# A change to a kernel

A Trainium2 kernel in Tile. Each change is traced through the code before it is run; then its result is given, and at the end why.

## The inputs

From the reference program:

~~~python
D_MODEL = 1024
BATCH = 1
SEQ = 1024
DEPTH = 1
GRID_W = 64
CTX_LEN = 256
D_MIX = D_MODEL
ML_HEADS = 4
ML_HEAD_DIM = 128
ML_WIDTH = ML_HEADS * ML_HEAD_DIM
HG_HEADS = 4
HG_HEAD_DIM = 128
HG_WIDTH = HG_HEADS * HG_HEAD_DIM
ML_COLS = 4 * ML_WIDTH + 4 * ML_HEADS
HG_COLS = 5 * HG_WIDTH
IN_COLS = ML_COLS + HG_COLS
CONV_W = 3
D_FF = 2816
ML_CHUNK = 64
HG_CHUNK = 32
N_MOD = 6
EPS = 1e-6
kernel_name = "hybrid_mlstm_hgrn2_convffn_prefix_block"
F32 = jnp.float32
_drawn_inputs = setup_inputs
def setup_inputs(seed: int = 0) -> dict:
    key = jax.random.key(seed)
    ks = jax.random.split(key, 24)
    nrm = lambda k, shape, s: jax.random.normal(k, shape, F32) * s
    L, D = DEPTH, D_MODEL
    gate_b = jnp.concatenate([
        nrm(ks[8], (L, ML_HEADS), 0.1),
        jnp.linspace(3.0, 6.0, ML_HEADS, dtype=F32)[None] + nrm(ks[9], (L, ML_HEADS), 0.1),
        nrm(ks[10], (L, ML_HEADS), 0.1),
        jnp.linspace(3.0, 6.0, ML_HEADS, dtype=F32)[None] + nrm(ks[11], (L, ML_HEADS), 0.1)], axis=-1)
    return {
        "x": nrm(ks[0], (BATCH, SEQ, D), 1.0),
        "c": nrm(ks[1], (BATCH, D), 1.0),
        "ctx": nrm(ks[2], (BATCH, CTX_LEN, D), 1.0),
        "c_ctx": nrm(ks[3], (D,), 1.0),
        "w_mod": nrm(ks[4], (L, D, N_MOD * D), D ** -0.5),
        "b_mod": nrm(ks[5], (L, N_MOD * D), 0.02),
        "norm1_w": 1.0 + nrm(ks[6], (L, D), 0.05),
        "w_in": nrm(ks[7], (L, D, IN_COLS), D ** -0.5),
        "mlstm_gate_b": gate_b,
        "mlstm_conv_w": nrm(ks[12], (L, CONV_W, CONV_W, 2 * ML_WIDTH), 1.0 / CONV_W),
        "mlstm_norm_w": 1.0 + nrm(ks[13], (L, ML_WIDTH), 0.05),
        "hgrn_lb_logits": nrm(ks[14], (2, L + 1, HG_WIDTH), 0.1),
        "hgrn_norm_w": 1.0 + nrm(ks[15], (L, HG_WIDTH), 0.05),
        "w_out": nrm(ks[16], (L, D_MIX, D), D_MIX ** -0.5),
        "norm2_w": 1.0 + nrm(ks[17], (L, D), 0.05),
        "w_up": nrm(ks[18], (L, D, 2 * D_FF), D ** -0.5),
        "ffn_conv_w": nrm(ks[19], (L, CONV_W, CONV_W, 2 * D_FF), 1.0 / CONV_W),
        "w_down": nrm(ks[20], (L, D_FF, D), D_FF ** -0.5),
        "final_norm_w": 1.0 + nrm(ks[21], (D,), 0.05),
    }
def setup_inputs(seed=0):
    import zlib
    import numpy as np
    out = dict(_drawn_inputs(seed))
    spreads = {}
    factors = {'ctx': 3.131,
     'norm1_w': 2.676,
     'mlstm_norm_w': 13.486,
     'hgrn_lb_logits': 8.0,
     'hgrn_norm_w': 3.017,
     'norm2_w': 4.051}
    for name, (base, spread) in spreads.items():
        noise = np.random.default_rng([zlib.crc32(name.encode()), seed]).standard_normal(out[name].shape)
        drawn = base * np.exp(spread * noise) if base else spread * noise
        out[name] = __import__('jax').numpy.asarray(drawn.astype(out[name].dtype))
    for name, factor in factors.items():
        out[name] = (out[name] * factor).astype(out[name].dtype)
    return out
~~~

## The kernel

This version passes the check below. Parts that the changes do not touch are left out, as marked.

~~~python
import itertools
import math
from contextlib import ExitStack
import concourse.bass as bass
import concourse.tile as tile
from concourse import bass_utils, mybir
from concourse._compat import with_exitstack
F32 = mybir.dt.float32
F32R = mybir.dt.float32r
I32 = mybir.dt.int32
AF = mybir.ActivationFunctionType
ALU = mybir.AluOpType
PSUM = bass.MemoryType.PSUM
DRAM = bass.MemoryType.DRAM
P = 128
D = 1024
KD = D // P
T = 1024
TC = 256
TA = T + TC
NCX = TC // P
NLT = T // P
# ... lines 23 to 28 left out
EPS = 1e-6
# ... lines 30 to 70 left out
def kernel_body(ctx: ExitStack, tc: tile.TileContext, A: dict, out: bass.AP):
    nc = tc.nc
    ms_cm = tc.manual_schedule(engines={mybir.EngineType.PE})
    ms_cm.__enter__()
    V, S, G, PE, SY = nc.vector, nc.scalar, nc.gpsimd, nc.tensor, nc.sync
# ... lines 76 to 83 left out
    def take(units, n):
        for _ in range(n):
            next(units, None)
# ... lines 87 to 92 left out
    SY.dma_start(out=cst, in_=A["cst"])
# ... lines 94 to 104 left out
    neghalf = cst[:, P + 89:P + 96]
# ... lines 106 to 110 left out
    scd = dp.tile([1, D], F32, name="scd")
    x1d = [dp.tile([P, D], F32, name=f"x1d{i}") for i in range(NLT)]
    def split_weights(src, eng=None, big=None):
        st = wp.tile([P, 8 * P], F32, name="wst", bufs=3)
        SY.dma_start(out=st, in_=src)
        halves = []
        for i in range(2):
# ... lines 118 to 122 left out
            halves.append((wh, wl))
        return halves
    hp_cm = pool("h", side="left")
    hp = hp_cm.__enter__()
# ... lines 127 to 139 left out
    vp = vp_cm.__enter__()
# ... lines 141 to 149 left out
    act_cm = tc.manual_schedule(engines={mybir.EngineType.Activation, mybir.EngineType.SP, mybir.EngineType.DVE,
                                         mybir.EngineType.Pool})
    act_cm.__enter__()
# ... lines 153 to 155 left out
    SY.dma_start(out=crow, in_=A["crow"])
    sel = sp.tile([P, 2], F32, name="sel")
    SY.dma_start(out=sel, in_=A["lmask0"][:, 0:2])
# ... lines 159 to 161 left out
    scb = [vp.tile([P, D], F32, name="scl"), sp.tile([P, D], F32, name="scb")]
    xk = [hp.tile([P, TA], F32, name=f"x{k}", tag=f"hl{k + 1}")[:, TC:TA] for k in range(KD - 1)]
    xk.append(stage("x7", 0))
# ... lines 165 to 173 left out
    for k in range(KD):
        SY.dma_start(out=xk[k], in_=A["xcT"][k * P:(k + 1) * P, TC:TA])
    for k in range(KD):
        for g, gs in enumerate(x7g):
            if k == 0:
                S.activation(ssq[g], xk[k][:, gs], AF.Square)
            elif k == KD - 1 or g == 0:
                w_ = gs if k == KD - 1 else slice(0, T)
                n_ = w_.stop - w_.start
                sq = sp2.tile([P, T], F32, name="sq", tag="ld", bufs=8)
                S.activation(sq[:, 0:n_], xk[k][:, w_], AF.Square)
            if k:
                V.tensor_tensor(ssq[g], ssq[g], sq[:, 0:512] if k == KD - 1 else sq[:, gs], op=ALU.add)
# ... lines 187 to 191 left out
    V.tensor_scalar(b1, bmod[:, 8:16], 1.0, None, op0=ALU.add)
    def row_rstd(src, m):
# ... lines 194 to 198 left out
        V.tensor_scalar(ms[:, 0:m], ss[:, 0:m], 1.0 / D, EPS, op0=ALU.mult, op1=ALU.add)
        G.tensor_tensor(rr[:, 0:m], ms[:, 0:m], neghalf[:, 0:m], op=ALU.pow)
# ... lines 201 to 210 left out
    def sh_load(k):
        modw["h", k] = sp2.tile([P, KD, P], F32, name="wsh", tag="ld", bufs=8)
        SY.dma_start(out=modw["h", k], in_=A["wsh"][k].rearrange("p (a c) -> p a c", a=KD))
    def sc_load(k):
        modw["c", k] = sp2.tile([P, D], F32, name="wsc", bufs=8)
        SY.dma_start(out=modw["c", k], in_=A["wsc"][D + k * P:D + (k + 1) * P, :])
# ... lines 217 to 226 left out
    def mod_out(k):
        V.tensor_scalar(modc[k][0], modw["p", k][:, P:P + 2], bmod[:, k:k + 1], None, op0=ALU.add)
    def mod_scale(k, j):
        aj = modc[k][1][:, j:j + 1]
        w = modw["c", k]
        V.scalar_tensor_tensor(w if j else stage("junk", 2), w, 1.0, scb[j], op0=ALU.mult, op1=ALU.mult, accum_out=aj)
        V.tensor_scalar(aj, aj, b1[:, k:k + 1], n1w[:, k:k + 1], op0=ALU.add, op1=ALU.mult)
# ... lines 234 to 242 left out
    def h_hi(k, j):
# ... lines 244 to 248 left out
        S.activation(hi, x_, AF.Identity, bias=sh[:, j:j + 1], scale=a1[:, j:j + 1])
        S.activation(x_, x_, AF.Identity, bias=sh[:, j:j + 1], scale=a1[:, j:j + 1])
    def h_lo(k, j):
# ... lines 252 to 255 left out
        if j == 0:
            V.scalar_tensor_tensor(lo, x_, modc[k][0][:, 0:1], raw(hi), op0=ALU.add, op1=ALU.subtract)
        else:
            V.tensor_tensor(lo, x_, raw(hi), op=ALU.subtract)
    def ctx_load():
        xc = [stage(f"xc{i}", 4 - i).rearrange("p (k t) -> p k t", k=4) for i in range(2)]
        cx["x"] = [xc[k // 4][:, k % 4, :] for k in range(KD)]
        for i in range(2):
            SY.dma_start(out=xc[i], in_=A["xcT"][4 * i * P:4 * (i + 1) * P, 0:TC].rearrange("(k p) t -> p k t", p=P))
    def ctx_square():
        cx["s"] = sp.tile([P, TC], F32, name="ssqc")
        for k in range(KD):
            x_ = cx["x"][k]
            if k == 0:
                S.activation(cx["s"], x_, AF.Square)
            else:
                sq = sp2.tile([P, TC], F32, name="sqc")
                S.activation(sq, x_, AF.Square)
                V.tensor_tensor(cx["s"], cx["s"], sq, op=ALU.add)
            yield
    def w_load(src, u):
        st = wp.tile([P, 8 * P], F32, name="wst", bufs=3)
        SY.dma_start(out=st, in_=src[u])
        return st
    def w_split(st, eng):
        hs_ = []
        for i in range(2):
# ... lines 283 to 287 left out
            hs_.append((wh, wl))
# ... lines 289 to 299 left out
    def mod2_tile(i, st=False, sc=None):
        w = sp2.tile([P, D], F32, name="wsc", bufs=8) if st else wp.tile([P, D], F32, name="wst", bufs=3)
        SY.dma_start(out=w, in_=A["wmod2"][i * P:(i + 1) * P, :])
        with tc.high_priority(offset=-HPM):
            V.scalar_tensor_tensor(w, w, 1.0, scb[0] if sc is None else sc, op0=ALU.mult, op1=ALU.mult,
                                     accum_out=mod2[:, i:i + 1])
# ... lines 306 to 308 left out
    lord = [(f, k) for f, k in zip(LOADS[::2], map(int, LOADS[1::2]))]
    def load(*upto):
        while lord:
            f, k = lord.pop(0)
            if f == "w":
                wvs.append(w_load(wv, k))
# ... lines 315 to 339 left out
    SY.dma_start(out=wgr, in_=A["wgt"].rearrange("p (a c) -> p a c", a=KD))
# ... lines 341 to 347 left out
    po = dict(zip(LAT0, [pls[0][:, 0:512], pls[0][:, 512:1024], pls[1][:, 0:512], pls[1][:, 512:1024], pc_tile("pv2")]))
    csq = ctx_square()
    order = [*range(KD // 2, KD), *range(KD // 2)]
    for k in range(KD):
# ... lines 352 to 364 left out
        if k == KD - 2:
            take(csq, NC0)
    load("w", 3)
    SY.dma_start(out=scd, in_=scb[0][0:1, :])
# ... lines 369 to 372 left out
    take(csq, KD - NC0)
    split(G)
    pls = [pl_tile("pv0"), pl_tile("pv1")]
    po = dict(zip([*LAT1, *CTX], [pls[0][:, 0:512], pls[0][:, 512:1024], pc_tile("pv2"), pls[1][:, 0:512], pls[1][:, 512:1024]]))
# ... lines 377 to 381 left out
    for k in range(KD):
# ... lines 383 to 391 left out
        mod_scale(order[k], 1)
# ... lines 393 to 395 left out
        if k in CTXH:
            h_ctx(order[4 * CTXH.index(k):4 * CTXH.index(k) + 4])
# ... lines 398 to 413 left out
    for i, k in enumerate(order):
# ... lines 415 to 419 left out
        if i == 3:
            wvs.append(w_load(A["wvhg"], 0))
# ... lines 422 to 434 left out
    act_cm.__exit__(None, None, None)
    act_cm = tc.manual_schedule(engines={mybir.EngineType.Activation})
    act_cm.__enter__()
# ... lines 438 to 441 left out
    def inproj_mm(halves, pl, pc):
        outs = [(pl[0], TC, TC + 512), (pl[1], TC + 512, TA)]
        if pc is not None:
            outs.append((pc, 0, TC))
        for k in range(KD):
# ... lines 447 to 452 left out
            yield
    TT = list(range(NCX, NCH)) + list(range(NCX))
    def mod2_finish():
        V.tensor_tensor(mod2, mod2, bmod[:, 16:48], op=ALU.add)
        V.scalar_tensor_tensor(a2, a2, 1.0, n2w, op0=ALU.add, op1=ALU.mult)
# ... lines 458 to 464 left out
    def tok_round(src, rnd, eng=None, mods=None, alt=False, nxt=None):
        po = list(two(pl_tile("pv0")))
# ... lines 467 to 472 left out
        for u in range(4):
            halves = nxt
            for kk in range(2):
                k = 2 * u + kk
                wh, wl = halves[kk]
                for i in range(5):
# ... lines 479 to 483 left out
                    yield
# ... lines 485 to 496 left out
    def filler(units, flips, slots):
        acc = [0.0, 0]
        def fill(n):
            acc[0] += n
            acc[1] += 1
            if flips is not None and acc[1] in slots:
                next(flips, None)
            while acc[0] >= 1.0:
                next(units, None)
                acc[0] -= 1.0
        return fill
    def zz_units(h, halves=None):
        st = {}
        nxt = [halves or split_weights(A["wcm"][CMO["zf"] + h], V)]
        def units():
            pc = pc_tile(f"pc{h}")
            for j, kind in enumerate(("zf", "zb")):
# ... lines 514 to 517 left out
                for k, _u in enumerate(inproj_mm(hv_, two(pl), pcs)):
                    if k == 1 and j == 0:
                        nxt.append(split_weights(A["wcm"][CMO["zb"] + h], V))
                    yield
# ... lines 522 to 526 left out
    hv = hv_cm.__enter__()
    vhg = [hv.tile([P, 512], F32, name=f"vhg{t}") for t in range(NCH)]
    def head_norm(hs, g, work, eng):
        s8 = work.tile([P, NLT], F32, name="s8", tag="s8")
        r8 = work.tile([P, NLT], F32, name="r8", tag="r8")
        g4 = slice(4 * g, 4 * g + 4)
        for c in range(4 * g, 4 * g + 4):
            sq = work.tile([P, P], F32, name="junk", tag="junk")
            S.activation(sq, hs[:, c, :], AF.Square, accum_out=s8[:, c:c + 1])
        V.tensor_scalar(s8[:, g4], s8[:, g4], 1.0 / P, EPS, op0=ALU.mult, op1=ALU.add)
        G.tensor_tensor(r8[:, g4], s8[:, g4], neghalf[:, 0:4], op=ALU.pow)
        eng.tensor_tensor(hs[:, g4, :], hs[:, g4, :], r8[:, g4].unsqueeze(2).to_broadcast([P, 4, P]), op=ALU.mult)
    def head_flip(hs, g, nwcol, mo, gated):
# ... lines 540 to 545 left out
        else:
            S.activation(mo[:, gs], pt, AF.Copy, scale=nwcol)
# ... lines 548 to 550 left out
    def lower_bounds():
        SY.dma_start(out=lbl, in_=A["lbl"].rearrange("p (a b c) -> p a b c", a=2, b=2))
        V.tensor_tensor(lbm, lbl[:, :, 0, :], lbl[:, :, 1, :], op=ALU.max)
        V.tensor_tensor(lbl, lbl, lbm.unsqueeze(2).to_broadcast([P, 2, 2, H]), op=ALU.subtract)
        S.activation(lbl, lbl, AF.Exp)
        V.tensor_tensor(lbm, lbl[:, :, 0, :], lbl[:, :, 1, :], op=ALU.add)
        V.reciprocal(lbm, lbm)
        V.tensor_tensor(lb, lbl[:, :, 0, :], lbm, op=ALU.mult)
        V.tensor_scalar(lbm, lb, -1.0, 1.0, op0=ALU.mult, op1=ALU.add)
    with ExitStack() as es:
# ... lines 561 to 564 left out
        SY.dma_start(out=mmask, in_=A["mmask"].rearrange("p (a b) -> p a b", a=2))
        convw = ml.tile([P, 8, 9], F32, name="convw")
        SY.dma_start(out=convw, in_=A["mlcw"].rearrange("p (a b) -> p a b", a=8))
        pass
        tasks = []
        acc = [0.0, 0.0]
        def work(n):
            acc[1] += n
            while acc[1] >= 1.0 and tasks:
                try:
                    next(tasks[0])
                    acc[1] -= 1.0
                except StopIteration:
                    tasks.pop(0)
            if not tasks:
                acc[1] = 0.0
# ... lines 581 to 590 left out
        orders = [list(range(NCH)), [1, 0] + list(range(NCH - 1, 1, -1))]
        def gate_math(units):
# ... lines 593 to 595 left out
            SY.dma_start(out=trif, in_=A["tri"].rearrange("p (a b) -> p a b", a=2))
# ... lines 597 to 599 left out
            V.tensor_tensor(g03, g03, gk3[:, :, 0:16], op=ALU.add)
# ... lines 601 to 609 left out
            S.activation(Fa, Fa, AF.Exp, scale=-1.0)
# ... lines 611 to 614 left out
            take(units, GF[1])
# ... lines 616 to 623 left out
            take(units, GF[2])
# ... lines 625 to 636 left out
            take(units, GF[3])
# ... lines 638 to 641 left out
            for step in range(NCH):
                for d in range(2):
# ... lines 644 to 646 left out
                    V.tensor_tensor(MN[:, d, c, :], MN[:, d, c, :], BL[:, d, c, :], op=ALU.add)
# ... lines 648 to 651 left out
            take(units, GF[4])
# ... lines 653 to 657 left out
            SY.dma_start(out=gd, in_=cm)
            take(units, GF[5])
            gtp = sc_tile("gtp")
            PE.matmul(gtp[:, 0:P], cm, ident, start=True, stop=True)
            V.tensor_tensor(flat(EM), B, gtp[:, 0:P], op=ALU.add)
            S.activation(flat(EM), flat(EM), AF.Exp, scale=-1.0)
            V.tensor_scalar(flat(EM), flat(EM), 1.0 / QS, None, op0=ALU.mult)
            for d in range(2):
                cs = slice(0, NCH)
                V.tensor_tensor(BL[:, d, cs], BL[:, d, cs], MN[:, d, cs], op=ALU.subtract)
                V.tensor_tensor(WS[:, d, cs], U[:, d, cs], BL[:, d, cs], op=ALU.add)
                V.tensor_tensor(DEC[:, d, cs], M[:, d, cs], BL[:, d, cs], op=ALU.add)
# ... lines 670 to 672 left out
        def conv_img(acc, src, wcol, kset=None):
            a3 = acc.rearrange("p (r c) -> p r c", c=GW)
            s3 = src.rearrange("p (r c) -> p r c", c=GW)
            S.activation(acc, src, AF.Copy, scale=wcol(4))
            yield
            for dy in (0, -1, 1):
                for dx in (-1, 0, 1):
                    if dy == 0 and dx == 0:
                        continue
                    if (dy, dx) != (0, -1):
                        yield
                    r0, r1 = max(0, -dy), GH - max(0, dy)
                    c0, c1 = max(0, -dx), GW - max(0, dx)
                    V.scalar_tensor_tensor(
                        a3[:, r0:r1, c0:c1], s3[:, r0 + dy:r1 + dy, c0 + dx:c1 + dx],
                        wcol((dy + 1) * 3 + dx + 1), a3[:, r0:r1, c0:c1], op0=ALU.mult, op1=ALU.add)
        def conv_row(acc, src, n, wcol):
            S.activation(acc, src, AF.Copy, scale=wcol(4))
            V.scalar_tensor_tensor(acc[:, 1:n], src[:, 0:n - 1], wcol(3), acc[:, 1:n], op0=ALU.mult, op1=ALU.add)
            V.scalar_tensor_tensor(acc[:, 0:n - 1], src[:, 1:n], wcol(5), acc[:, 0:n - 1], op0=ALU.mult, op1=ALU.add)
        def ml_units(h):
# ... lines 694 to 701 left out
            def units():
                for j, (kind, with_ctx) in enumerate(specs):
# ... lines 704 to 706 left out
                    for k, _u in enumerate(inproj_mm(halves, two(pl), pc)):
                        if k == 1 and j < 2:
                            nxt.append(sp_(j + 1))
                        if k == KD - 1:
# ... lines 711 to 713 left out
                            else:
                                tasks.append(t_)
                        yield
            return units(), st
        def ml_k(h, pl, pc, st):
# ... lines 719 to 721 left out
            yield from conv_img(kt[:, TC:TA], pl, wk)
            conv_row(kt[:, 0:TC], pc, TC, wk)
            yield
# ... lines 725 to 730 left out
            yield
        def ml_q(h, pl, pc, st):
# ... lines 733 to 735 left out
            yield from conv_img(qt, pl, wq)
            sq = ml4.tile([P, T], F32, name="msq", tag="w4")
            S.activation(sq, qt, AF.Sigmoid)
            G.tensor_tensor(qt, qt, sq, op=ALU.mult)
            yield
        def ml_o(h, pl, pc, st):
# ... lines 742 to 744 left out
            yield
        def ml_prep(h, qt):
            Wt = []
            Qs = []
            for d in range(2):
                g4 = ml4.tile([P, NLT, P], F32, name="g4", tag="w4")
                SY.dma_start(out=g4, in_=gdv[h, d * 16 + NCX:d * 16 + NCH, :].partition_broadcast(P))
                w4 = ml4.tile([P, NLT, P], F32, name="w4t", tag="w4")
                V.tensor_tensor(w4, g4, mmask[:, d, :].unsqueeze(1).to_broadcast([P, NLT, P]), op=ALU.max)
                for c in range(NLT):
                    S.activation(w4[:, c, :], w4[:, c, :], AF.Exp, scale=-1.0, bias=U[:, d, NCX + c, h:h + 1])
                G.tensor_tensor(g4, g4, M[:, d, NCX:NCH, h:h + 1].to_broadcast([P, NLT, P]), op=ALU.subtract)
                S.activation(g4, g4, AF.Exp, scale=-1.0)
                V.tensor_tensor(g4, g4, qt.rearrange("p (c t) -> p c t", c=NLT), op=ALU.mult)
                Wt.append(w4)
                Qs.append(g4)
            return Wt, Qs
        def ml_scan(h, cur, fill, rate, pre):
# ... lines 763 to 775 left out
            def update_(d, Cst, c, first, eng=None):
# ... lines 777 to 783 left out
                else:
                    V.scalar_tensor_tensor(Cn, Cst, DEC[:, d, c, h:h + 1], st[:, 0:P + 1], op0=ALU.mult, op1=ALU.add)
                return Cn
            def lead(d):
                Cs = []
                for i in range(NCX + 1):
                    Cs.append(update(d, Cs[-1] if Cs else None, orders[d][i], i == 0, V if LE[d] == "V" else G))
# ... lines 791 to 793 left out
            with tc.high_priority(offset=HPP):
                Wt, Qs = pre or ml_prep(h, qt)
# ... lines 796 to 806 left out
            hs = ml4.tile([P, NLT, P], F32, name="hs", tag="w4")
            for d in range(2):
                order = orders[d]
                Cs = lead(1) if d else Cs0
                lat = order[NCX:]
                groups = [lat[0:3], lat[3:6], lat[6:8]]
                for grp in groups:
# ... lines 814 to 817 left out
                    for c in grp:
                        j = c - lo
                        i = order.index(c)
                        PE.matmul(ndv[:, j, :], Wt[d][:, c - NCX, :], vml[c][:, h, :], start=True, stop=False)
                        PE.matmul(ndv[:, j, :], Qs[d][:, c - NCX, :], Cs[i - 1], start=False, stop=True)
                        if i + 1 < NCH - 1:
                            Cs.append(update(d, Cs[-1], order[i + 1], False))
                        fill(rate)
                    hpc = tc.high_priority(offset=HPD)
                    hpc.__enter__()
# ... lines 828 to 836 left out
                    else:
                        for j in range(n):
                            V.scalar_tensor_tensor(hs[:, l0 + j, :], ndv[:, j, 0:P], dn[:, j, :], hs[:, l0 + j, :],
                                                   op0=ALU.mult, op1=ALU.add)
                    hpc.__exit__(None, None, None)
# ... lines 842 to 844 left out
        def ml_flip(h, hs, sg):
            for g in range(2):
                head_flip(hs, g, mlnw[:, h:h + 1], sg, True)
                yield
            SY.dma_start(out=mixd[h], in_=sg)
        units, cur = ml_units(0)
        def busy(units, n):
            for j, _u in enumerate(units):
# ... lines 853 to 855 left out
                yield
        units = itertools.chain(vhg_round(0, nxt), busy(units, 3))
        gate_math(units)
        act_cm.__exit__(None, None, None)
        run(units)
        rnd1 = busy(vhg_round(1), 0.5)
        take(rnd1, 36)
        work(1000)
        pre = ml_prep(0, cur["q"])
        run(rnd1)
        flips = None
        for h in range(H):
# ... lines 868 to 876 left out
            hs_ = ml_scan(h, cur, fill, RL if last else (R0 if h == 0 else R1), pre)
            pre = None
# ... lines 879 to 890 left out
    vp_cm.__exit__(None, None, None)
    sgp_cm = pool("sg", bufs=3, side="right")
    sgp = sgp_cm.__enter__()
    with ExitStack() as es:
# ... lines 895 to 901 left out
        SY.dma_start(out=lmask, in_=A["lmask"].rearrange("p (a b) -> p a b", a=5))
        lmask0 = hg.tile([P, 32], F32, name="lmask0")
        SY.dma_start(out=lmask0, in_=A["lmask0"])
        def q_evac(st, pls):
            QQ = hg2.tile([P, 2, T], F32, name="QQ")
# ... lines 907 to 911 left out
        def q_units(h, st, after):
            halves = split_weights(A["wcm"][CMO["hq"] + h], V)
            def units():
                pl = two(pl_tile(f"pl_hq{h}"))
                for k, _u in enumerate(inproj_mm(halves, pl, None)):
# ... lines 917 to 920 left out
                    yield
            return units()
        def hg_units(h):
            st = {}
            hold = []
            qu = q_units(h, st, lambda: hold.append(split_weights(A["wcm"][CMO["zf"] + h], V)))
            def units():
                yield from qu
                zu, zst = zz_units(h, hold[0])
                st.update(zst)
                for _u in zu:
                    st.update(zst)
                    yield
            return units(), st
        def hg_gates(h, st, KK, FF, d):
            for X, sgn in ((FF, 1.0), (KK, -1.0)):
                for (c0, c1, src) in ((0, TC, st[d][0]), (TC, TA, st[d][1])):
                    S.activation(X[:, d, c0:c1], src, AF.Sigmoid, scale=sgn)
                if sgn > 0:
                    G.tensor_scalar(X[:, d, :], X[:, d, :], lbm[:, d, h:h + 1], lb[:, d, h:h + 1], op0=ALU.mult, op1=ALU.add)
# ... lines 941 to 944 left out
        def qview(QQ, ci, o, n, Bl):
            return bass.AP(QQ.tensor, QQ.offset + ci * P + o,
                           [list(QQ.ap[0]), [2 * Bl, n // (2 * Bl)], [T + Bl, 2], [1, Bl]])
        lefts = []
        def hg_scan(h, KK, FF, QQ, fill, RT, done):
            Ad = hg.tile([P, NLT, HB], F32, name="Ad")
            Tps = [None, None]
            for l in range(-1, NLEV):
                Bl = 1 << max(l, 0)
                for g in range(2):
# ... lines 955 to 957 left out
                    if l < 5:
                        ks = slice(TC + g * 512, TC + (g + 1) * 512)
                        X = hg2.tile([P, 512], F32, name="X")
                        if l < 0:
                            V.tensor_tensor(X, KK[:, 0, ks], KK[:, 1, ks], op=ALU.add)
                        else:
                            src = bass.AP(KK.tensor, KK.offset + TC + g * 512,
                                          [list(KK.ap[0]), [2 * Bl, 512 // (2 * Bl)], [TA + Bl, 2], [1, Bl]])
# ... lines 966 to 1000 left out
                    kv = bass.AP(KK.tensor, KK.offset + c0, [list(KK.ap[0]), [TA + Bl, 2], [2 * Bl, nk], [1, Bl]])
                    tk = bass.AP(FF.tensor, FF.offset + c0 + Bl, [list(FF.ap[0]), [TA - Bl, 2], [2 * Bl, nk], [0, Bl]])
                    V.tensor_tensor(kv, kv, tk, op=ALU.mult)
                    nq = 512 // (2 * Bl)
                    for d in range(2):
                        qv = bass.AP(QQ.tensor, QQ.offset + (1 - d) * T + g * 512 + (1 - d) * Bl,
                                     [list(QQ.ap[0]), [2 * Bl, nq], [1, Bl]])
                        tq = bass.AP(FF.tensor, FF.offset + d * TA + TC + g * 512 + d * Bl,
                                     [list(FF.ap[0]), [2 * Bl, nq], [0, Bl]])
# ... lines 1010 to 1015 left out
            At = hg.tile([P, NLT, P], F32, name="At")
# ... lines 1017 to 1021 left out
            SS = hg.tile([P, 2, NLT, P], F32, name="SS")
            vs = slice(h * P, (h + 1) * P)
            prev = [None, None]
            orders = [list(range(NCH)), [1, 0] + list(range(NCH - 1, 1, -1))]
            for g in range(3):
                idx = list(range(4 * g, min(4 * g + 4, NCH - 1)))
                n = len(idx)
                KTs = []
                for d in range(2):
# ... lines 1031 to 1037 left out
                    KTs.append(KT)
# ... lines 1039 to 1042 left out
                for d in range(2):
# ... lines 1044 to 1048 left out
                    hpc.__enter__()
                    for jj, i in enumerate(idx):
# ... lines 1051 to 1055 left out
                        else:
                            V.scalar_tensor_tensor(dst, prev[d], tot[:, d, c:c + 1], sj, op0=ALU.mult, op1=ALU.add)
                        prev[d] = dst
                    hpc.__exit__(None, None, None)
            return At, SS
        def hg_out(h, QQ, At, SS, mid=iter(())):
            vs = slice(h * P, (h + 1) * P)
            hs = hg.tile([P, NLT, P], F32, name="hs")
# ... lines 1064 to 1076 left out
        def hg_flip(h, hs):
            mo = hg.tile([P, T], F32, name="mo", tag="At")
            for g in range(2):
                head_flip(hs, g, hgnw[:, h:h + 1], mo, False)
                yield
            SY.dma_start(out=mixd[4 + h], in_=mo)
        def gate_units(h, sg):
            halves = split_weights(A["wcm"][CMO["hg"] + h], V)
            pl = pl_tile(f"pl_hg{h}")
            for k, _u in enumerate(inproj_mm(halves, two(pl), None)):
# ... lines 1087 to 1089 left out
                yield
# ... lines 1091 to 1093 left out
        SY.dma_start(out=sc2, in_=scd.partition_broadcast(P))
        def with_mods(units, steps):
            for j, _u in enumerate(units):
# ... lines 1097 to 1099 left out
                yield
        hs = None
        for h in range(H):
# ... lines 1103 to 1108 left out
            QQ = stt["q"]
# ... lines 1110 to 1112 left out
            else:
# ... lines 1114 to 1116 left out
                for i in range(H):
                    sgs.append(sgp.tile([P, T], F32, name="sg") if i < 3 else hg2.tile([P, T], F32, name="sg3", tag="QQ"))
                    seq.append(gate_units(i, sgs[i]))
# ... lines 1120 to 1123 left out
            def done():
                for _ in units:
                    pass
                if h == H - 1:
                    hp_cm.__exit__(None, None, None)
                    opp_cm = pool("op", side="left")
                    lefts.append((opp_cm, opp_cm.__enter__()))
# ... lines 1131 to 1141 left out
        def mix_load(k):
            st = opp.tile([P, T], F32, name="mst", bufs=2)
            SY.dma_start(out=st, in_=mixd[k])
# ... lines 1145 to 1167 left out
        def out_first():
# ... lines 1169 to 1171 left out
            yield
            for k in range(KD):
# ... lines 1174 to 1189 left out
                if k == FLIP + 2:
                    g1bc = opp.tile([P, D], F32, name="g1bc")
                    bcast_cols(g1bc, mod2[:, 0:KD], pts)
                    pts.append(g1bc)
                out_k(accs, k, halves)
                yield
            pts.append(nxt)
# ... lines 1197 to 1202 left out
    sgp_cm.__exit__(None, None, None)
    hv_cm.__exit__(None, None, None)
    h2_cm = pool("h2", side="right")
    h2p = h2_cm.__enter__()
    h2h = [h2p.tile([P, T], F32R, name=f"h2h{k}") for k in range(KD)]
    h2l = [h2p.tile([P, T], F32R, name=f"h2l{k}") for k in range(KD)]
    with ExitStack() as es:
        o2 = es.enter_context(pool("o2", bufs=2, side="right"))
        def out_x1(accs):
            x1s = {}
            for t, po in accs.items():
                x1 = o2.tile([P, D], F32, name="x1", bufs=3)
# ... lines 1215 to 1222 left out
        def out_norm(x1s, eng):
            prev = None
            for t, x1 in list(x1s.items()) + [(None, None)]:
                if t is not None:
                    xt = o2.tile([P, D], F32, name="xt", bufs=5)
                    SY.dma_start(out=xt, in_=A["x"][t * P:(t + 1) * P, :])
                    eng.tensor_tensor(x1, x1, xt, op=ALU.add)
                    SY.dma_start(out=x1d[t], in_=x1)
                    s1 = o2.tile([P, 2], F32, name="s1", bufs=4)
                    S.activation(xt, x1, AF.Square, accum_out=s1[:, 0:1])
                    G.tensor_scalar(s1[:, 0:1], s1[:, 0:1], 1.0 / D, EPS, op0=ALU.mult, op1=ALU.add)
                    G.tensor_tensor(s1[:, 1:2], s1[:, 0:1], neghalf[:, 0:1], op=ALU.pow)
                if prev is not None:
                    xt_, x1_, s1_, t_ = prev
                    S.activation(xt_, x1_, AF.Copy, scale=s1_[:, 1:2])
# ... lines 1238 to 1240 left out
                yield
        def norm_t(xn, tps):
            grp = list(xn)
# ... lines 1244 to 1246 left out
            for k0 in range(0, KD, per):
# ... lines 1248 to 1252 left out
                for k in range(k0, k0 + per):
                    tv = tb[:, (k - k0) * n:(k - k0 + 1) * n]
                    S.activation(h2h[k][:, ts_], tv, AF.Identity, bias=sh2[:, k:k + 1], scale=a2[:, k:k + 1])
                    tmp = o2.tile([P, 384], F32, name="ntmp")
                    with tc.high_priority(offset=HPN):
                        V.tensor_scalar(tmp[:, 0:n], tv, a2[:, k:k + 1], sh2[:, k:k + 1], op0=ALU.mult, op1=ALU.add)
                        V.tensor_tensor(h2l[k][:, ts_], tmp[:, 0:n], raw(h2h[k][:, ts_]), op=ALU.subtract)
                yield
        ms_cm.__exit__(None, None, None)
        ms_cm = tc.manual_schedule(engines={mybir.EngineType.PE, mybir.EngineType.Activation})
        ms_cm.__enter__()
        xn = out_x1(accs)
        for grp in ((3, 4, 5), (6, 7)):
# ... lines 1266 to 1269 left out
            for k in range(KD):
                halves = wq.pop(0)
                if k + 2 < KD:
                    wq.append(wout_halves(k + 2, k % 3 == 0, G if k in PW else V))
                elif k + 1 < KD:
                    wq.append(wout_halves(0) if grp[0] == 3 else split_weights(A["wup"][0], V))
                elif grp[0] == 3:
                    wq.append(wout_halves(1))
# ... lines 1278 to 1293 left out
        wq.append(split_weights(A["wup"][NF], G))
        next(chain)
        next(chain)
        for ct in (0, NF):
# ... lines 1298 to 1300 left out
            early.append((pl, halves))
# ... lines 1302 to 1306 left out
    opp_cm.__exit__(None, None, None)
    ms_cm.__exit__(None, None, None)
# ... lines 1309 to 1316 left out
    g2bc = Gp.tile([P, D], F32, name="g2bc")
    with ExitStack() as es:
# ... lines 1319 to 1323 left out
        SY.dma_start(out=fcw, in_=A["ffcw"].rearrange("p (a b) -> p a b", b=9))
        def up(ct):
            j, b = ct % NF, ct // NF
            if j == 0:
                return early[b][0]
            halves = split_weights(A["wup"][ct])
            pl = big_tile(2 * j + b, "pu")
            for g in range(2):
                up_half(pl, halves, g)
            return pl
        def conv2(acc, src, wcol):
            a3 = acc.rearrange("p (r c) -> p r c", c=GW)
            s3 = src.rearrange("p (r c) -> p r c", c=GW)
            S.activation(acc, src, AF.Copy, scale=wcol(4))
            for dy in (0, -1, 1):
                for dx in (-1, 0, 1):
                    if dy == 0 and dx == 0:
                        continue
                    r0, r1 = max(0, -dy), GH - max(0, dy)
                    c0, c1 = max(0, -dx), GW - max(0, dx)
                    V.scalar_tensor_tensor(
                        a3[:, r0:r1, c0:c1], s3[:, r0 + dy:r1 + dy, c0 + dx:c1 + dx],
                        wcol((dy + 1) * 3 + dx + 1), a3[:, r0:r1, c0:c1], op0=ALU.mult, op1=ALU.add)
        pst = {}
        def g_pool(j):
            return Gp if j < NGL else Gr
        def down_ops(c, dh, kind):
            if c % 2 == 0:
                st = wp.tile([P, 2, 512], F32, name="wst", bufs=3)
                SY.dma_start(out=st, in_=A["wdown"][dh, c // 2].rearrange("p (a b) -> p a b", a=2))
                pst["s"] = st
                if kind == 2:
                    pst["w"] = [g_pool(c - NF + NL + i).tile([P, 2, 512], F32R, name="wd", tag=f"G{c - NF + NL + i}")
                                for i in range(2)]
            src = pst["s"][:, c % 2, :]
            if kind == 2:
                wh, wl = [w[:, c % 2, :] for w in pst["w"]]
                gh, gl = [g_pool(j).tile([P, T], F32R, name="gd", tag=f"G{j}")
                          for j in range(NL + 2 * (c - NF + NL), NL + 2 * (c - NF + NL) + 2)]
            else:
                wh = wp.tile([P, 512], F32R, name="wh", bufs=4)
                wl = wp.tile([P, 512], F32R, name="wl", bufs=4)
                if kind:
                    gh, gl = [lo.tile([P, T], F32R, name="gd", tag=f"L{2 * (c % 2) + i}") for i in range(2)]
                else:
                    gh = Gr.tile([P, T], F32R, name="gh")
                    gl = Gr.tile([P, T], F32R, name="gl")
            S.copy(wh, src)
            G.tensor_tensor(wl, src, raw(wh), op=ALU.subtract)
            S.copy(gh, Gt[c])
            (G if dh == 0 and c < 3 else V).tensor_tensor(gl, Gt[c], raw(gh), op=ALU.subtract)
            return gh, gl, wh, wl
        def up_src(ct, last):
            pl = up(ct)
            if not last:
                return pl
            src = fp.tile([P, T], F32, name="src", tag="cb")
            S.copy(src, pl)
            return src
        for j in range(NF):
            if j < len(MOVE):
                for k in MOVE[j]:
                    SY.dma_start(out=raw(low[0][k]), in_=raw(h2h[k]))
                    SY.dma_start(out=raw(low[1][k]), in_=raw(h2l[k]))
            if j == len(MOVE) + 1:
                h2h[:], h2l[:] = low
                h2_cm.__exit__(None, None, None)
                Gr = ctx.enter_context(pool("Gr", side="right"))
                Gt.extend(Gr.tile([P, T], F32, name=f"G{i}") for i in range(NGL, NF))
            if j == NF - 1:
                pre0 = down_ops(0, 0, 0)
            pl = up_src(j, j == NF - 1)
            conv2(Gt[j], pl, lambda i: fcw[:, j, i:i + 1])
            S.activation(Gt[j], Gt[j], AF.Silu)
            pl = up_src(NF + j, j == NF - 1)
            cb = fp.tile([P, T], F32, name="cb", tag="cb")
            conv2(cb, pl, lambda i: fcw[:, NF + j, i:i + 1])
            G.tensor_tensor(Gt[j], Gt[j], cb, op=ALU.mult)
    dn_ = ctx.enter_context(pool("dn", bufs=2, side="right"))
    d1 = ctx.enter_context(pool("d1", bufs=1, side="right"))
    fnw = d1.tile([P, D], F32, name="fnw")
    SY.dma_start(out=fnw, in_=A["fnw"].partition_broadcast(P))
# ... lines 1406 to 1412 stand in the diff
        pp = [big_tile(i, "pd") for i in range(NLT // 2)]
        po = [pp[t % 4][:, (t // 4) * 512:(t // 4 + 1) * 512] for t in range(NLT)]
        def part(c, last, dh=dh):
            return down_ops(c, dh, 2 if last else 1)
        def mm(t, c, gh, gl, wh, wl):
            ts_ = slice(t * P, (t + 1) * P)
            for pi, (x, w) in enumerate(((gh, wh), (gh, wl), (gl, wh))):
                PE.matmul(po[t], x[:, ts_], w,
                          start=(c == 0 and pi == 0), stop=(c == NF - 1 and pi == 2))
        n = NF - NL * dh
        for c in range(n):
            if dh == 0 and 6 <= c < 6 + NLT:
                SY.dma_start(out=ys[c - 6], in_=x1d[c - 6])
# ... lines 1426 to 1431 stand in the diff
        def evac(t):
            if not yt:
                pair = lo.tile([P, T], F32, name="ytmp", tag=f"L{next(slots)}")
                yt.extend((pair[:, 0:512], pair[:, 512:1024]))
# ... lines 1436 to 1466 stand in the diff
                mm(t, n + i, *ops)
            cur = (t, acc(t, evac(t)))
# ... lines 1469 to 1475 stand in the diff
    f = np.float32
    x = np.asarray(inp["x"])[0]
    ctx = np.asarray(inp["ctx"])[0]
    w_in = np.asarray(inp["w_in"])[0]
    w_mod = np.asarray(inp["w_mod"])[0]
    b_mod = np.asarray(inp["b_mod"])[0]
    hb = 4 * 512 + 16
    colsets = []
    for base in (0, 512, 1536, hb, hb + 512, hb + 1024, hb + 2048):
        for i in range(4):
            colsets.append(w_in[:, base + i * 128: base + (i + 1) * 128])
    pack = lambda w: np.ascontiguousarray(w.reshape(KD, P, P).transpose(1, 0, 2).reshape(P, KD * P))
    tokpack = lambda w: np.ascontiguousarray(w.reshape(4, 2, P, 512).transpose(0, 2, 1, 3).reshape(4, P, 1024))
    col = lambda v: np.ascontiguousarray(v.reshape(-1, P).T)
    w_up = np.asarray(inp["w_up"])[0]
    p = np.arange(P)
    s, t = p[:, None], p[None, :]
    lm = []
    for l in range(5):
        same = (s >> (l + 1)) == (t >> (l + 1))
        opp = ((s >> l) & 1) != ((t >> l) & 1)
        lm.append((same & opp).astype(np.int32).reshape(4, 32, 4, 32)[np.arange(4), :, np.arange(4), :].reshape(P, 32))
    mm = [np.where(s <= t, -BIG, BIG).astype(f), np.where(s >= t, -BIG, BIG).astype(f)]
    tri = [(s <= t).astype(f), (s >= t).astype(f)]
    w1 = w_mod[:, :2048].reshape(KD, P, 2, KD, P)
    cwpack = lambda w, n: np.ascontiguousarray(w.reshape(9, n, P).transpose(2, 1, 0).reshape(P, n * 9))
    lbl = np.asarray(inp["hgrn_lb_logits"]).reshape(2, 2, 4, P).transpose(3, 0, 1, 2).reshape(P, 16)
    cvec = np.stack([np.asarray(inp["c"])[0], np.asarray(inp["c_ctx"])])
    return {
        "x": np.ascontiguousarray(x),
        "xcT": np.ascontiguousarray(np.concatenate([ctx, x], axis=0).T),
        "wsh": np.ascontiguousarray(w1[:, :, 0].transpose(2, 1, 0, 3).reshape(KD, P, KD * P)),
        "wsc": np.ascontiguousarray(w_mod[:, :2048].T),
        "crow": np.ascontiguousarray(cvec),
        "wmod2": np.ascontiguousarray(w_mod[:, 2048:].T),
        "cst": np.ascontiguousarray(np.concatenate([
            np.eye(P, dtype=f), col(b_mod), col(np.asarray(inp["norm1_w"])[0]), col(np.asarray(inp["norm2_w"])[0]),
            col(np.asarray(inp["mlstm_norm_w"])[0]), col(np.asarray(inp["hgrn_norm_w"])[0]),
            cvec.reshape(16, P).T, np.concatenate([np.asarray(inp["mlstm_gate_b"])[0], np.zeros(P - 16, f)])[:, None],
            np.full((P, 7), -0.5, f)],
            axis=1)),
        "wgt": np.ascontiguousarray(w_in[:, 2048:2064].reshape(KD, P, 16).transpose(1, 0, 2).reshape(P, KD * 16)),
        "wcm": np.stack([pack(np.ascontiguousarray(c)) for c in colsets]),
        "wvml": tokpack(np.ascontiguousarray(w_in[:, 1024:1536])),
        "wvhg": tokpack(np.ascontiguousarray(w_in[:, hb + 1536:hb + 2048])),
        "mlcw": cwpack(np.asarray(inp["mlstm_conv_w"])[0], 8),
        "ffcw": cwpack(np.asarray(inp["ffn_conv_w"])[0], 2 * NF),
        "lbl": np.ascontiguousarray(lbl),
        "wout": np.ascontiguousarray(np.asarray(inp["w_out"])[0]),
        "wup": np.stack([pack(np.ascontiguousarray(w_up[:, i * P:(i + 1) * P])) for i in range(2 * NF)]),
        "wdown": np.ascontiguousarray(np.asarray(inp["w_down"])[0].reshape(NF // 2, 2, P, 2, 512).transpose(3, 0, 2, 1, 4)
                                      .reshape(2, NF // 2, P, 1024)),
        "fnw": np.ascontiguousarray(np.asarray(inp["final_norm_w"])[None]),
        "tri": np.ascontiguousarray(np.concatenate(tri, axis=1)),
        "mmask": np.ascontiguousarray(np.concatenate(mm, axis=1)),
        "lmask0": np.ascontiguousarray(np.tile(np.eye(32, dtype=f), (4, 1))),
        "lmask": np.ascontiguousarray(np.concatenate(lm, axis=1)),
    }
def kernel(**inputs):
    import numpy as _np
    import concourse.bacc as _bacc
    import concourse.tile as _tile
    from concourse import mybir as _mybir
    from concourse.bass_utils import run_bass_kernel_spmd as _run
    nc = _bacc.Bacc("TRN2", target_bir_lowering=False, num_devices=1)
    arrays, args = {}, {}
    for name, a in host_layout(inputs).items():
        arrays[f"in_{name}_dram"] = a
        args[name] = nc.dram_tensor(f"in_{name}_dram", a.shape, _mybir.dt.from_np(a.dtype), kind="ExternalInput").ap()
    o = nc.dram_tensor("out_0_dram", (T, D), F32, kind="ExternalOutput").ap()
    with _tile.TileContext(nc) as tc:
        kernel_body(tc, args, o)
    r = _run(nc, [arrays], core_ids=[0])
    return r.results[0]["out_0_dram"].reshape(1, T, D)
~~~

## The check

Each version is built for the chip and then run in the instruction-level simulator with its race detector on. The run must end, and the outputs must be finite and agree with the reference within bounds. A version can fail by a data race, a semaphore race, a deadlock, NaN or inf, wrong values, a read of memory that it has not written, or a refusal by the build. The simulator fills memory that was never written with NaN and refuses most reads of bytes that still belong to an earlier tile. Tile gives a tile its slot at its first write; tiles of one tag take their slots in the order in which the code first writes them, while other ready work may be reordered; a deadlock over slots is found when the kernel is built.

## Change 1, to the kernel above

~~~diff
--- before.py
+++ after.py
@@ -1406,7 +1406,7 @@
     ms_cm = tc.manual_schedule(engines={mybir.EngineType.PE})
     ms_cm.__enter__()
     ys = [lo.tile([P, D], F32, name=f"y{t}", tag=f"L{4 + t}") for t in range(NLT)]
-    s0 = d1.tile([P, NLT, 2], F32, name="s0")
+    s0 = d1.tile([P, NLT, 4], F32, name="s0")
     pre = [pre0]
     for dh in range(2):
         ds_ = slice(dh * 512, (dh + 1) * 512)
@@ -1426,6 +1426,11 @@
             ops = pre.pop(0) if pre else part(c, False)
             for t in (0, 4, 1, 5, 2, 6, 3, 7):
                 mm(t, c, *ops)
+            if dh and c + 2 < n:
+                pre.append(part(c + 2, False))
+                take(late[0], 2)
+                if c > 3:
+                    take(late[1], 1)
         rest = [part(c, True) for c in range(n, NF)]
         yt = []
         slots = itertools.cycle(range(12, 16))
@@ -1436,31 +1441,45 @@
             tmp = yt.pop(0)
             V.tensor_tensor(tmp, po[t], g2bc[:, ds_], op=ALU.mult)
             return tmp
-        def acc(t, tmp):
+        def acc(t, tmp, dh=dh, ds_=ds_):
             y = ys[t][:, ds_]
             V.tensor_tensor(y, y, tmp, op=ALU.add)
             sq = dn_.tile([P, 512], F32, name="fsq")
-            S.activation(sq, y, AF.Square, accum_out=s0[:, t, dh:dh + 1])
+            S.activation(sq, y, AF.Square, scale=D ** -0.5, accum_out=s0[:, t, dh:dh + 1])
             return y
         if dh == 0:
             order = (0, 4, 1, 5, 2, 6, 3, 7)
+            ms_cm.__exit__(None, None, None)
+            ms_cm = tc.manual_schedule(engines={mybir.EngineType.PE, mybir.EngineType.DVE, mybir.EngineType.Activation,
+                                                mybir.EngineType.Pool})
+            ms_cm.__enter__()
+            pre = [part(0, False, 1)]
             tmps = [evac(t) for t in order]
-            pre = [part(c, False, 1) for c in range(2)]
-            for t, tmp in zip(order, tmps):
-                y = acc(t, tmp)
-                G.tensor_tensor(y, y, fnw[:, ds_], op=ALU.mult)
+            pre.append(part(1, False, 1))
+            def sums(todo, acc=acc):
+                for t, tmp in todo:
+                    acc(t, tmp)
+                    yield
+            def scaled(fs=fnw[:, ds_]):
+                for t in order:
+                    y = ys[t][:, 0:512]
+                    G.tensor_scalar(s0[:, t, 0:1], s0[:, t, 0:1], 1.0, EPS, op0=ALU.mult, op1=ALU.add)
+                    G.tensor_tensor(y, y, fs, op=ALU.mult)
+                    yield
+            late = (sums(list(zip(order, tmps))), scaled())
             continue
-        def final(t, y):
-            rs = dn_.tile([P, 2], F32, name="rs")
-            G.tensor_tensor(rs[:, 0:1], s0[:, t, 0:1], s0[:, t, 1:2], op=ALU.add)
-            G.tensor_scalar(rs[:, 0:1], rs[:, 0:1], 1.0 / D, EPS, op0=ALU.mult, op1=ALU.add)
-            G.tensor_tensor(rs[:, 1:2], rs[:, 0:1], neghalf[:, 0:1], op=ALU.pow)
-            S.activation(ys[t][:, 0:512], ys[t][:, 0:512], AF.Copy, scale=rs[:, 1:2])
-            V.scalar_tensor_tensor(y, y, rs[:, 1:2], fnw[:, ds_], op0=ALU.mult, op1=ALU.mult)
-            SY.dma_start(out=out[t * P:(t + 1) * P, :], in_=ys[t])
-        ms_cm.__exit__(None, None, None)
-        ms_cm = tc.manual_schedule(engines={mybir.EngineType.PE, mybir.EngineType.DVE})
-        ms_cm.__enter__()
+        def final(t, y, one=True):
+            G.tensor_tensor(s0[:, t, 3:4], s0[:, t, 0:1], s0[:, t, 1:2], op=ALU.add)
+            rs = dn_.tile([P, 1], F32, name="rs")
+            G.tensor_tensor(rs, s0[:, t, 3:4], neghalf[:, 0:1], op=ALU.pow)
+            S.activation(ys[t][:, 0:512], ys[t][:, 0:512], AF.Copy, scale=rs)
+            if not one:
+                S.dma_start(out=out[t * P:(t + 1) * P, 0:512], in_=ys[t][:, 0:512])
+            V.scalar_tensor_tensor(y, y, rs, fnw[:, ds_], op0=ALU.mult, op1=ALU.mult)
+            if one:
+                SY.dma_start(out=out[t * P:(t + 1) * P, :], in_=ys[t])
+            else:
+                SY.dma_start(out=out[t * P:(t + 1) * P, 512:1024], in_=y)
         pend = None
         for t in range(NLT):
             for i, ops in enumerate(rest):
@@ -1469,7 +1488,7 @@
             if pend is not None:
                 final(*pend)
             pend = cur
-        final(*pend)
+        final(*pend, False)
     ms_cm.__exit__(None, None, None)
 def host_layout(inp):
     import numpy as np
~~~

### Trace

1. The hunks, in order.
- Hunk 1: `s0` grows from `[P, NLT, 2]` to `[P, NLT, 4]` in pool `d1`.
- Hunk 2: in the dh=1 `c` loop, `pre.append(part(c + 2, False))` prefetches on tags `wst`, `wh`, `wl`, `L0`..`L3`; `take(late[0], 2)` and `take(late[1], 1)` run deferred dh=0 work.
- Hunk 3a: `acc` binds `dh`, `ds_` as defaults; Square gets `scale=D ** -0.5`.
- Hunk 3b: the manual schedule over PE, DVE, Activation, Pool starts at the end of dh=0; `part(0, False, 1)` moves before the evacs; `sums` and `scaled` become generators; EPS is added into `s0[:, t, 0:1]`.
- Hunk 3c: `final` sums into `s0[:, t, 3:4]`; `rs` is `[P, 1]`; the store can split into two halves, one issued by `S.dma_start`.
- Hunk 4: the last `final` runs with `one=False`.

2. Constants. NF = 2816/128 = 22, NLT = 8. NL is defined in lines left out. It can be bounded from the tags: for kind 2, `gd` uses `G{j}` with j up to NL + 2(NL−1) + 1 = 3NL − 1, which must be a retired `Gt` index below n = 22 − NL, so NL ≤ 5 and n ≥ 17 for dh=1. The guard `c + 2 < n` holds for c = 0..14 at least.

3. Do the generators finish? `late[0]`: two per trip, c=0 gives t=0,4; c=1 gives 1,5; c=2 gives 2,6; c=3 gives 3,7. Later takes hit `next(units, None)` on an exhausted generator. `late[1]` runs for c=4..11, eight units, t=0 first and t=7 last. Each `next` does its work before `yield`, so eight calls cover eight tiles. 11 + 2 < 17, so both complete before `rest`.

4. Closures. `sums(todo, acc=acc)` keeps the dh=0 `acc`, whose defaults are dh=0 and `slice(0, 512)`. `scaled(fs=fnw[:, ds_])` binds `fnw[:, 0:512]` at definition; in the `dh` loop `order` is set only under `if dh == 0`. The deferred work addresses columns 0:512 and `s0[:, t, 0:1]`, as before.

5. Values. Square of y·(1/32) accumulated gives Σy²/1024 per half. `scaled` makes column 0 equal to that plus EPS, once per tile. `final` forms column 3 = column 0 + column 1, then `pow` with `neghalf[:, 0:1]`: (mean + EPS)^−0.5, the old quantity. Does the `fnw` multiply precede the Square? In code order `acc(t)` (c ≤ 3) precedes `scaled` for t (c ≥ 4), and Tile orders the Pool write of `y` after the ScalarE read. Column 2 of `s0` is never read; column 3 is written before its read; column 1 is written by `acc(t, evac(t))` before `final(t)`. The Trainium skill, "GPSIMD Engine Reference", warns that consecutive Pool instructions are no barrier between cores; these operate on the same partitions and Tile tracks the dependency on `s0`.

6. Prefetch for dh=1. `pre` enters holding parts 0 and 1. c=0 pops 0, appends 2; c=1 pops 1, appends 3; c=n−3 appends n−1; c=n−2 and n−1 pop the last two. Inside the loop `part` has default dh=1. The order of `down_ops` calls stays ascending, so `pst["s"]` set at even c serves c+1: the evacs between part 0 and part 1 do not touch `pst`.

7. Slots. `wh`/`wl` have bufs=4; after `mm(c)` is issued, parts c+1 and c+2 are live, within four. `gd` for part c+2 uses `L{2*(c%2)+i}`, the tags of part c, whose last readers are `mm(·, c)`, issued earlier on PE and dependent only on earlier work. So `S.copy(gh, Gt[c])` for c+2 waits on work ahead of it in every queue. The `bufs` of pool `lo` is in lines left out; one slot suffices here.

8. Is moving `part(0, False, 1)` ahead of the evacs a cycle under in-order DVE? It needs `L0`, `L1`, last read by `mm(·, 20)` of dh=0; `wh` from part 18; `wst`. Its `V.tensor_tensor(gl, ...)` waits only on dh=0 matmuls and ScalarE copies. The evacs follow on DVE and wait on `mm(·, 21)`. Part 1 needs `L2`, `L3`, read by `mm(·, 21)`. dh=1 `mm(t, 0)` writes fresh `big_tile` tiles whose banks free when the evacs have read the old `pp`; the evacs are ahead of everything dependent on dh=1 matmuls. No edge points backward.

9. Lifetime of `tmps`. Eight halves take four pairs, `L12`..`L15`. `ys` holds `L4`..`L11`, `gd` holds `L0`..`L3`, so no tag collides. The pairs now live until c=3 of dh=1. The next `ytmp` on `L12` comes in the dh=1 tail, after `sums` in DVE order. `yt` and `slots` are rebuilt per dh.

10. `fsq`, pool `dn` with bufs=2: written by ScalarE only, in order; eight deferred writes then eight tail writes rotate through two slots without a reader. `rs` has two slots; `final(t)` writes it on Pool, and its readers on ScalarE and DVE from `final(t−2)` precede in code order.

11. The manual schedule now also pins Activation and Pool for all of dh=1. Queue neighbours in the tail: ScalarE runs Square(t), then Copy for t−1, which waits on Pool's `pow`, which waits on Square(t−1), already issued. DVE runs evac(t), add(t), then the `rs` multiply for t−1. `rest` copies into `G` tags wait on `Gt[j]` readers with j ≤ 3NL−1 < n, all issued in earlier parts. SP stays free to reorder; its `wst` loads wait on ScalarE and Pool readers of earlier parts. The context is entered once at the end of dh=0 and left once after the loop; the old mid-dh=1 switch is removed, so enter and exit pair up.

12. Split store, t=7. `S.dma_start` reads `ys[7][:, 0:512]` after the ScalarE Copy that writes it; Tile adds that wait. The Trainium skill, "DMA: Bandwidth & Descriptors", lists ACT as an HWDGE issuer for plain copies, and this one is fp32 to fp32 from SBUF. `SY` stores `y`, columns 512:1024, after the DVE multiply. The DRAM columns are disjoint and together cover the row block; rows are 2 KiB runs, 128 partitions.

13. Operands and space. Pool touches only SBUF (`s0`, `rs`, `ys`, `fnw`, `neghalf` and the tiles of `down_ops`). An immediate scale with an accumulator output is allowed for ACTIVATE, per the Trainium skill, "ScalarE activation tables: per-element evaluation and per-set limits". `s0` grows from 64 to 128 bytes per partition; `rs` shrinks.

14. Weighing. No step reaches a fault. The riskiest new access is the deferred read of `tmps` and `ys` during dh=1, closed by `acc(t, tmp, dh=dh, ds_=ds_)` with `acc=acc` and by step 3's count; next is a slot deadlock under four in-order queues, for which steps 7, 8 and 11 show only backward-in-code waits. The forecast is that the version passes.

Verdict before the run: it passes the check (chance of passing: 85 in 100).

### Result

The version passed the check. It also gave the right result on a Trainium2 chip.

## Why change 1 passed

A near version read memory that it had not written, or went out of bounds:

~~~text
RuntimeError: Attempt to read data for sbuf tensor s0_11029 (id: 1329) accessed memory that's potentially conflicting with
  - ntmp_7778 (line 1256, id: 1021)
~~~

From that version to this one:

~~~diff
--- before.py
+++ after.py
@@ -1442,5 +1442,5 @@
             V.tensor_tensor(tmp, po[t], g2bc[:, ds_], op=ALU.mult)
             return tmp
-        def acc(t, tmp):
+        def acc(t, tmp, dh=dh, ds_=ds_):
             y = ys[t][:, ds_]
             V.tensor_tensor(y, y, tmp, op=ALU.add)
~~~

The change defers the `dh == 0` sums into the `dh == 1` loop: `sums` is a generator, run by `take(late[0], 2)` on trips c = 0 to 3. The rule comes from the code and from Python: a closure reads `dh` and `ds_` when it is called, and by then `dh` is 1 and `ds_` is `slice(512, 1024)`. `def acc(t, tmp, dh=dh, ds_=ds_)` fixes 0 and `slice(0, 512)` at definition, so the deferred Square writes `accum_out=s0[:, t, dh:dh + 1]` into column 0.

The near version has `def acc(t, tmp):`. There the deferred calls add into columns 512 to 1024 of `ys[t]` and write column 1 of `s0`. Column 0 is never written before `G.tensor_scalar(s0[:, t, 0:1], s0[:, t, 0:1], 1.0, EPS, ...)` in `scaled` reads it, first at c = 4 for t = 0. The message names `s0_11029` and `ntmp_7778`, but not the instruction; that read is the only printed read of `s0` that meets bytes not yet written, bytes still belonging to the earlier `ntmp` tile. The original kernel also had `def acc(t, tmp):`; it called `acc` inside the same `dh` trip, so the names still held the right values. On a chip the near version would use stale bytes in the norm and misplace the first half's sums (not run).

The trace in hindsight. The bound NL ≤ 5 of step 2, repeated in step 11 as 3NL − 1 < n, does not follow from the printed lines. Step 4 decided it, with step 3's count: the defaults on `acc` keep the deferred work on column 0 of `s0` and columns 0 to 512, and step 14 named that line as the guard. Steps 2, 3 and 11 rested on a bound for `NL`, whose definition is left out; recounted, the highest tag is `G{3NL − 1}`, taken by part 21. With one slot a tag, it need only name a `Gt` that an earlier part has copied, so 3NL − 1 < 21, NL ≤ 7 and n ≥ 15; step 3's last take, at c = 11, still meets `c + 2 < n`. Steps 7 and 9 rested on the unprinted `bufs` of `lo`, step 8 on the unprinted `big_tile`. The result settles these: the build found no slot deadlock under the wider manual schedule, and both generators finished.

To carry over. When a change defers a closure defined in a Python loop into a later trip, through a generator, list the loop names it reads and check that each is bound at definition or not set again before the call. Then count the `take` calls against the units, and find the writer of each column before its first read.
